# A change to a kernel

A Trainium2 kernel in Tile. Each change is traced through the code before it is run; then its result is given, and at the end why.

## The inputs

From the reference program:

~~~python
D_MODEL = 1024
BATCH = 1
SEQ = 512
DEPTH = 2
GRID_W = 64
CTX_LEN = 256
Q_BLOCK = 128
ROPE_THETA = 10000.0
EPS = 1e-6
N_MOD = 6
N_BRANCH = 3
CONV_DIM = 512
CONV_WIDTH = 31
MLA_HEADS = 8
MLA_Q_RANK = 384
MLA_KV_RANK = 256
MLA_NOPE = 64
MLA_ROPE = 32
MLA_V = 64
MLA_QK = MLA_NOPE + MLA_ROPE
GQA_HEADS = 8
GQA_KV_HEADS = 2
GQA_HEAD_DIM = 64
GQA_GROUP = GQA_HEADS // GQA_KV_HEADS
D_FF = 2816
FFN_CONV_WIDTH = 3
MLA_SCALE = MLA_QK ** -0.5
GQA_SCALE = GQA_HEAD_DIM ** -0.5
SECTION_WIDTHS = (2 * CONV_DIM, MLA_Q_RANK, MLA_KV_RANK, MLA_ROPE,
                  GQA_HEADS * GQA_HEAD_DIM, GQA_KV_HEADS * GQA_HEAD_DIM, GQA_KV_HEADS * GQA_HEAD_DIM,
                  N_BRANCH * D_MODEL)
IN_COLS = 2 * CONV_DIM + MLA_Q_RANK + MLA_KV_RANK + MLA_ROPE + (GQA_HEADS + 2 * GQA_KV_HEADS) * GQA_HEAD_DIM + N_BRANCH * D_MODEL
kernel_name = 'hybrid_conv_mla_gqa_dit_trunk'
~~~

The reference program's inputs, by name, type and shape:

~~~text
x: float32 [1, 512, 1024]
c: float32 [1, 1024]
ctx: float32 [1, 256, 1024]
c_ctx: float32 [1024]
w_mod: float32 [2, 1024, 6144]
b_mod: float32 [2, 6144]
g_norm1: float32 [2, 1024]
g_norm2: float32 [2, 1024]
w_in: float32 [2, 1024, 5536]
b_gate: float32 [2, 3072]
conv_dw_w: float32 [2, 31, 512]
conv_dw_b: float32 [2, 512]
conv_ln_g: float32 [2, 512]
conv_ln_b: float32 [2, 512]
w_conv_out: float32 [2, 512, 1024]
g_q_a: float32 [2, 384]
w_q_b: float32 [2, 384, 768]
g_kv_a: float32 [2, 256]
w_kv_b: float32 [2, 256, 1024]
g_mla_q: float32 [2, 96]
g_mla_k: float32 [2, 96]
w_mla_o: float32 [2, 512, 1024]
g_gqa_q: float32 [2, 64]
g_gqa_k: float32 [2, 64]
w_gqa_o: float32 [2, 512, 1024]
w_out: float32 [2, 1024, 1024]
w_up: float32 [2, 1024, 5632]
ffn_dw_w: float32 [2, 3, 5632]
ffn_dw_b: float32 [2, 5632]
w_down: float32 [2, 2816, 1024]
~~~

## The kernel

This version passes the check below. Parts that the changes do not touch are left out, as marked.

~~~python
from collections import deque
from contextlib import ExitStack
import concourse.bass as bass
import concourse.tile as tile
from concourse import mybir
from concourse._compat import with_exitstack
F32 = mybir.dt.float32
F32R = mybir.dt.float32r
I32 = mybir.dt.int32
AF = mybir.ActivationFunctionType
ALU = mybir.AluOpType
AX = mybir.AxisListType
L, D, NX, NCTX = 2, 1024, 512, 256
T = NX + NCTX
KD = D // 128
CW, CD = 31, 512
NH = 8
QK, NOPE, ROPE = 96, 64, 32
DFF = 2816
KF = DFF // 128
GROUPS = [6, 6, 5, 5]
EPS = 1e-6
MLA_SCALE = QK ** -0.5
GQA_SCALE = NOPE ** -0.5
RAW_BUFS, SPLIT_BUFS, BIG_BUFS, HALF_BUFS = 4, 4, 42, 11
LAG = 4
DVE_HI, DVE_LO = (0,), (5,)
V_BMOD, V_GN1, V_GN2, V_BG = 0, 48, 56, 64
V_CW, V_CB, V_LG, V_LB = 88, 212, 216, 220
V_GQA, V_GKVA, V_FW, V_FB, V_N = 224, 227, 229, 361, 405
G_MQ, G_MK, G_GQ, G_GK = 0, 96, 192, 256
XS, CS = (0, NX, 0), (NX, NCTX, 1)
XA, XB = (0, NX // 2, 0), (NX // 2, NX // 2, 0)
class Step:
    def __init__(self, blocks, fn, budget):
        self.blocks, self.fn, self.budget = blocks, fn, budget
class Feeder:
    def __init__(self, blocks, load, split):
        self.blocks, self.load, self.split = blocks, load, split
        self.n_load = self.n_split = self.n_take = self.n_done = 0
        self.raw, self.ready = {}, {}
        self.hold = 0
    def feed(self):
        moved = True
        while moved:
# ... lines 46 to 50 left out
            if self.n_split < self.n_load:
                if not self.blocks[self.n_split][2]:
                    self.n_split += 1
                    moved = True
# ... lines 55 to 58 left out
    def take(self, n):
        self.feed()
        r = []
        for i in range(self.n_take, self.n_take + n):
            r.append(self.ready[i] if self.blocks[i][2] else self.raw[i])
        self.n_take += n
        return r
    def release(self):
        if self.n_done < self.n_take:
            i = self.n_done
            (self.ready if self.blocks[i][2] else self.raw).pop(i)
            self.n_done += 1
            self.feed()
@with_exitstack
def trunk_kernel(ctx: ExitStack, tc: tile.TileContext, x_t, ctx_t, cc, vec, grow, ident, rope,
# ... lines 74 to 76 left out
    def nm(s):
        uid[0] += 1
        return f"{s}_{uid[0]}"
    const = ctx.enter_context(tc.tile_pool(name="const", bufs=1))
    rawp = ctx.enter_context(tc.tile_pool(name="rawp", bufs=RAW_BUFS))
    hip = ctx.enter_context(tc.tile_pool(name="hip", bufs=SPLIT_BUFS))
    lop = ctx.enter_context(tc.tile_pool(name="lop", bufs=SPLIT_BUFS))
    bigp = ctx.enter_context(tc.tile_pool(name="bigp", bufs=BIG_BUFS))
    pp = ctx.enter_context(tc.tile_pool(name="pp", bufs=HALF_BUFS))
    smp = ctx.enter_context(tc.tile_pool(name="smp", bufs=12))
    psp = ctx.enter_context(tc.tile_pool(name="psp", bufs=8, space=bass.MemoryType.PSUM))
    drp = ctx.enter_context(tc.tile_pool(name="drp", bufs=1, space=bass.MemoryType.DRAM))
    ctx.enter_context(tc.manual_schedule())
    def big(s, dt=F32):
        return bigp.tile([128, T], dt, tag="big", name=nm(s))
    def half(s, dt=F32):
        return pp.tile([128, 512], dt, tag="half", name=nm(s))
    def small(s):
        return smp.tile([128, 48], F32, tag="sm", name=nm(s))
    def psum(s):
        return psp.tile([128, 512], F32, tag="ps", name=nm(s))
    def dram(s, shape, dt=F32):
        return drp.tile(shape, dt, name=nm(s))
# ... lines 100 to 102 left out
    V, P = nc.vector, nc.gpsimd
    def cpA(o, i, scale=1.0):
        act(out=o, in_=i, func=AF.Copy, scale=scale)
    def cpV(o, i):
        V.tensor_copy(out=o, in_=i)
    def tt(e, o, a, b, op):
        e.tensor_tensor(out=o, in0=a, in1=b, op=op)
    def stt(o, a, s, b, op0, op1):
        V.scalar_tensor_tensor(out=o, in0=a, scalar=s, in1=b, op0=op0, op1=op1)
    def f(ap):
        return ap.bitcast(F32)
    def warm(func):
        act(out=small("warm")[:, 0:1], in_=ones[:, 0:1], func=func)
    idn = const.tile([128, 128], F32, name="idn")
    ones = const.tile([128, 128], F32, name="ones")
    cs = const.tile([128, KD, 32], F32, name="cs")
    vct = const.tile([128, V_N], F32, name="vct")
    vm = [const.tile([128, V_BG], F32, name=f"vm{l}") for l in range(L)]
    gg = const.tile([128, 320], F32, name="gg")
    mods = [const.tile([128, 48, 2], F32, name=f"mods{l}") for l in range(L)]
    am = [[const.tile([128, KD, 2], F32, name=f"am{l}{i}") for i in range(2)] for l in range(L)]
    mxs = [const.tile([128, 128], F32, name=f"mxs{i}") for i in range(2)]
    kr = const.tile([128, 6, ROPE], F32, name="kr")
    cct = const.tile([128, KD, 2], F32, name="cct")
# ... lines 127 to 133 left out
    def add(blocks, fn, budget=(0, 0)):
        steps.append(Step(blocks, fn, budget))
    def W(ap, n):
        return (ap, n, True)
    def R(ap, n):
        return (ap, n, False)
    def wload(blk):
        ap, n, _ = blk
        r = rawp.tile([128, 1024], F32, tag="raw", name=nm("raw"))
        dma(r[:, 0:n], ap)
        return r
    def wsplit(blk, r):
        n = blk[1]
        hi = hip.tile([128, 1024], F32R, tag="hi", name=nm("hi"))
        lo = lop.tile([128, 1024], F32R, tag="lo", name=nm("lo"))
        cpA(hi[:, 0:n], r[:, 0:n])
        tt(V, lo[:, 0:n], r[:, 0:n], f(hi[:, 0:n]), ALU.subtract)
        return hi, lo
    feeder = Feeder([], wload, wsplit)
    bgq, cvq = deque(), deque()
    def pump(bv, bp):
        while bgq and bv > 0:
            x = bgq.popleft()
            if x is None:
                break
            x[1]()
            bv -= x[0]
        while cvq and bp > 0:
            c, fn = cvq.popleft()
            fn()
            bp -= c
    def gemm(pss, wts, acts, kts=None):
        n = len(wts)
        for k in (range(n) if kts is None else kts):
            (wh, wl), (ah, al) = wts[k], acts[k]
            for j, (w, a) in enumerate(((wh, ah), (wh, al), (wl, ah))):
                for p, (c0, cn, _) in pss:
                    mm(p[:, 0:cn], lhsT=w, rhs=a[:, c0:c0 + cn],
                       start=(k == 0 and j == 0), stop=(k == n - 1 and j == 2))
    def ktiles(b, k0, n, m=128):
        hi, lo = b
        return [(hi[:, (k0 + k) * m:(k0 + k + 1) * m], lo[:, (k0 + k) * m:(k0 + k + 1) * m]) for k in range(n)]
    def rsqrt_parts(z, n):
        def start():
            v = z["v"]
            y, z["t"], h = small("rsy"), small("rst"), small("rsh")
            z["y"], z["h"] = y, h
            V.tensor_scalar(y[:, :n].bitcast(I32), v[:, :n].bitcast(I32), 1, None, op0=ALU.logical_shift_right)
            V.tensor_scalar(y[:, :n].bitcast(I32), y[:, :n].bitcast(I32), -1.0, float(0x5F3759DF),
                            op0=ALU.mult, op1=ALU.add)
            V.tensor_scalar(h[:, :n], v[:, :n], -0.5, None, op0=ALU.mult)
        def newton():
            y, t, h = z["y"], z["t"], z["h"]
            tt(V, t[:, :n], y[:, :n], y[:, :n], ALU.mult)
            tt(V, t[:, :n], t[:, :n], h[:, :n], ALU.mult)
            stt(y[:, :n], t[:, :n], 1.5, y[:, :n], ALU.add, ALU.mult)
        return [(0.6, start)] + [(0.8, newton)] * 3
    def rsqrt(v, n):
        z = {"v": v}
        for _, p in rsqrt_parts(z, n):
            p()
        return z["y"]
    def colsum(acc, t0, nt):
        p = psum("cs")
        for t in range(nt):
            mm(p[:, t:t + 1], lhsT=acc[:, (t0 + t) * 128:(t0 + t + 1) * 128], rhs=ones[:, 0:1], start=True, stop=True)
        return p
    def rstd(p, nt, d):
        v = small("rsv")
        V.tensor_scalar(v[:, :nt], p[:, :nt], 1.0 / d, EPS, op0=ALU.mult, op1=ALU.add)
        return rsqrt(v, nt)
    def bcast(o, r, t0, nt):
        for s0 in range(0, nt, 4):
            p = psum("bc")
            n = min(4, nt - s0)
            for t in range(n):
                mm(p[:, t * 128:(t + 1) * 128], lhsT=r[:, s0 + t:s0 + t + 1].to_broadcast([128, 128]),
                   rhs=idn[:], start=True, stop=True)
            cpA(o[:, (t0 + s0) * 128:(t0 + s0 + n) * 128], p[:, 0:n * 128])
    class SumSq:
        def __init__(self):
            self.acc, self.seen = big("ssq"), set()
        def add(self, srcs):
            fresh = [s for s in srcs if s[1] not in self.seen]
            rest = [s for s in srcs if s[1] in self.seen]
            for s, c0, n in fresh:
                act(out=self.acc[:, c0:c0 + n], in_=s, func=AF.Square)
                self.seen.add(c0)
            if rest:
                sq = big("sq")
                for s, c0, n in rest:
                    act(out=sq[:, c0:c0 + n], in_=s, func=AF.Square)
                    tt(V, self.acc[:, c0:c0 + n], self.acc[:, c0:c0 + n], sq[:, c0:c0 + n], ALU.add)
    class Norm:
        def __init__(self, l, which, X, chunks):
            self.l, self.which, self.X, self.chunks = l, which, X, chunks
            self.ss, self.r, self.rb, self.H = SumSq(), {}, None, None
        def square(self, k, cis):
            self.ss.add([(self.X[k][:, c0:c0 + n], c0, n) for c0, n, _ in (self.chunks[i] for i in cis)])
        def sums(self, ci):
            c0, n, _ = self.chunks[ci]
            self.r[ci] = rstd(colsum(self.ss.acc, c0 // 128, n // 128), n // 128, D)
        def spread(self, ci):
            c0, n, _ = self.chunks[ci]
            if self.rb is None:
                self.rb = big("rb")
            bcast(self.rb, self.r[ci], c0 // 128, n // 128)
# ... lines 241 to 260 left out
    def first_quad(b, norm, tiles, done):
        H = norm.H
        ws = [ktiles(x, 0, KD) for x in b]
        late = len(norm.chunks) > 1 and 1 not in norm.r
        for ci, ch in enumerate(norm.chunks):
            ps = [[(p, s) for p, s in t if s == ch] for t in tiles]
# ... lines 267 to 324 left out
    def bg_step(n=1):
        for _ in range(n):
            if bg:
                mod_step(*bg.pop(0))
    st = {}
# ... lines 330 to 349 left out
    def setup_sq(_):
        for k in range(KD):
            st["n1"].square(k, [0, 1])
    def setup_norm(_):
        for ci in range(2):
            st["n1"].sums(ci)
    def setup_norm2(_):
        for ci in range(2):
            st["n1"].spread(ci)
    def layer(l):
# ... lines 360 to 367 left out
        def vcol(o):
            return vv[:, o:o + 1]
        def gain_load(_):
            if l > 0:
                dma(vct[:], vec[l])
            else:
                st["n1"].apply(0)
                st["n1"].apply(1)
        add([], gain_load)
        def late_loads(_):
            dma(gg[:], grow[l:l + 1, :].to_broadcast([128, 320]))
            tt(V, gg[:, G_MQ:G_MQ + NOPE], gg[:, G_MQ:G_MQ + NOPE], gg[:, G_MK:G_MK + NOPE], ALU.mult)
            st["rp"] = big("rp")
            dma(st["rp"][:], rope)
            if l == 0:
                dma(vm[1][:], vec[1, :, 0:V_BG])
        def glu_g(j, pg):
            sg = big("sg")
            for p, s in pg:
                act(out=sg[:, s[0]:s[0] + s[1]], in_=p[:, 0:s[1]], func=AF.Sigmoid)
            st["sg"] = sg
# ... lines 389 to 397 left out
                def fn():
                    d = i - CW // 2
                    w = vcol(V_CW + j * CW + i)
                    tmp = big("ct") if onpool else None
                    for s in qseg:
                        a0, a1 = s[0] + max(0, -d), s[0] + s[1] - max(0, d)
                        if tmp is None:
                            stt(acc[:, a0:a1], y[:, a0 + d:a1 + d], w, acc[:, a0:a1], ALU.mult, ALU.add)
                        else:
                            cpA(tmp[:, a0:a1], y[:, a0 + d:a1 + d], w)
                            tt(P, acc[:, a0:a1], acc[:, a0:a1], tmp[:, a0:a1], ALU.add)
# ... lines 409 to 412 left out
        def glu0(b):
            n1 = st["n1"]
            tiles = [[(psum("gl"), s) for s in qseg] for _ in range(4)]
            def done(i):
                (glu_a if i % 2 else glu_g)(i // 2, tiles[i])
            first_quad(b, n1, tiles, done)
            st["H"] = n1.H
            st.pop("n1")
            st.pop("X")
        add([W(w_a[l, i], 1024) for i in range(4)], glu0)
        for j in range(2, 4):
            def gfn(b, j=j):
                pg = [(psum("gg"), s) for s in qseg]
                gemm(pg, ktiles(b[0], 0, KD), st["H"])
                glu_g(j, pg)
            def afn(b, j=j):
                pa = [(psum("ga"), s) for s in qseg]
                gemm(pa, ktiles(b[0], 0, KD), st["H"])
                glu_a(j, pa)
# ... lines 432 to 454 left out
        def tok(wsrc, nb, kper, ncols, nt, evac, pre=None, tb=None):
            acc = {}
            for bi in range(nb):
                def fn(b, bi=bi):
                    H = st["H"]
# ... lines 460 to 477 left out
        def lat_rstd():
            st["rqa"] = rstd(colsum(st.pop("qass").acc, 0, nq), nq, 384)
            st["rkva"] = rstd(colsum(st.pop("kvass").acc, 0, 6), 6, 256)
        def kkv_evac(t, p):
            if t == 0:
                st["gt"] = [big("gt") for _ in range(6)]
            c = cpV if t == 5 else cpA
            c(kr[:, t, :], p[:, 0:32])
            c(st["gt"][t][:, 512:768], p[:, 32:288])
        def gq_evac(t, p):
            (cpA if t % 2 else cpV)(st["gt"][t][:, 0:512], p[:])
# ... lines 489 to 491 left out
        def rope_kr():
            rp = st["rp"].rearrange("p (t c) -> p t c", c=192)
            q4, tmp = ROPE // 4, half("rt")
            tv = tmp[:, 0:4 * ROPE].rearrange("p (t a b e) -> p t a b e", t=4, a=2, b=2)
            v = kr[:, 0:4, :]
            v5 = v.rearrange("p t (a b e) -> p t a b e", a=2, b=2)
            s5 = rp[:, :, ROPE:2 * ROPE].rearrange("p t (a b e) -> p t a b e", a=2, b=2)
            for a in range(2):
                for bb in range(2):
                    tt(P, tv[:, :, a, bb, :], v5[:, :, a, 1 - bb, :], s5[:, :, a, bb, :], ALU.mult)
            tt(P, v, v, rp[:, :, 0:ROPE], ALU.mult)
            tt(P, v, v, tmp[:, 0:4 * ROPE].rearrange("p (t e) -> p t e", t=4), ALU.add)
# ... lines 504 to 518 left out
        def head_ss(view, nh, hd, dst):
            sq = half("hs") if nh * hd <= 512 else big("hs")
            sv = sq[:, 0:nh * hd].rearrange("p (h e) -> p h e", h=nh)
            act(out=sv, in_=view, func=AF.Square)
            V.tensor_reduce(out=dst, in_=sv, axis=AX.X, op=ALU.add)
        def qproj(b):
            qa = st["qa"]
            Q = [big("qm") for _ in range(nq)]
# ... lines 527 to 544 left out
            def a(t):
                def fn():
                    if t == 0:
                        ss[0] = small("qss")
                    head_ss(st["Q"][t].rearrange("p (h e) -> p h e", h=8), 8, QK, ss[0][:, t * 8:t * 8 + 8])
                return fn
            def b():
                r3 = small("rqb")
                cpV(r3[:, 0:n].rearrange("p (t h) -> p t h", h=8),
                    st["rqa"][:, 0:nq].unsqueeze(2).to_broadcast([128, nq, 8]))
                v = small("qv")
                tt(V, v[:, :n], ss[0][:, :n], r3[:, :n], ALU.mult)
                tt(V, v[:, :n], v[:, :n], r3[:, :n], ALU.mult)
                V.tensor_scalar(v[:, :n], v[:, :n], 1.0 / QK, EPS, op0=ALU.mult, op1=ALU.add)
                y[0] = rsqrt(v, n)
                tt(V, y[0][:, :n], y[0][:, :n], r3[:, :n], ALU.mult)
            def c(t):
                def fn():
                    qv = st["Q"][t].rearrange("p (h e) -> p h e", h=8)
                    for h in range(8):
                        stt(qv[:, h, :], qv[:, h, :], y[0][:, t * 8 + h:t * 8 + h + 1], gg[:, G_MQ:G_MQ + QK],
                            ALU.mult, ALU.mult)
                    if t < 4:
                        rope_tok(V, qv[:, :, NOPE:QK], 8, ROPE, t, 0)
                return fn
# ... lines 570 to 577 left out
                def view(t, c0=c0, nh=nh):
                    return st["gt"][t][:, c0:c0 + nh * 64].rearrange("p (h e) -> p h e", h=nh)
                def a(t, nh=nh, ss=ss, view=view):
                    def fn():
                        if t == 0:
                            ss[0] = small("gss")
                        head_ss(view(t), nh, 64, ss[0][:, t * nh:(t + 1) * nh])
                    return fn
                def b(n=n, ss=ss, y=y):
                    v = small("gv")
                    V.tensor_scalar(v[:, :n], ss[0][:, :n], 1.0 / 64, EPS, op0=ALU.mult, op1=ALU.add)
                    y[0] = rsqrt(v, n)
                def c(t, nh=nh, g0=g0, y=y, view=view):
                    def fn():
                        qv = view(t)
                        for h in range(nh):
                            stt(qv[:, h, :], qv[:, h, :], y[0][:, t * nh + h:t * nh + h + 1], gg[:, g0:g0 + 64],
                                ALU.mult, ALU.mult)
                        if t < 4:
                            rope_tok(V, qv, nh, 64, t, 64)
                    return fn
# ... lines 599 to 620 left out
            def a():
                t0, t1 = big("la"), big("lb")
                tt(V, t0[:, :nT], acc[0][:, :nT], acc[3][:, :nT], ALU.add)
                tt(V, t1[:, :nT], acc[1][:, :nT], acc[2][:, :nT], ALU.add)
                tt(V, t0[:, :nT], t0[:, :nT], t1[:, :nT], ALU.add)
                z["s"] = t0
            def b():
                z["pm"] = [(psum("mu"), s) for s in qseg]
                for p, s in z["pm"]:
                    mm(p[:, 0:s[1]], lhsT=ones[:], rhs=z["s"][:, s[0]:s[0] + s[1]], start=True, stop=True)
                z["ss"] = SumSq()
            def c(j):
                def fn():
                    for p, s in z["pm"]:
                        cc_ = slice(s[0], s[0] + s[1])
                        stt(acc[j][:, cc_], p[:, 0:s[1]], -1.0 / CD, acc[j][:, cc_], ALU.mult, ALU.add)
                    z["ss"].add([(acc[j][:, s[0]:s[0] + s[1]], s[0], s[1]) for s in qseg])
                return fn
            def d():
                z["r"] = rstd(colsum(z["ss"].acc, 0, nq), nq, CD)
            def e():
                z["rb"] = big("lrb")
                bcast(z["rb"], z["r"], 0, nq)
            def g(j):
                def fn():
                    a_, sg = acc[j], [half("lsg") for _ in qseg]
                    hi, lo = big("ch", F32R), big("cl", F32R)
                    stt(a_[:, :nT], a_[:, :nT], vcol(V_LG + j), z["rb"][:, :nT], ALU.mult, ALU.mult)
                    for (c0, n, i), t in zip(qseg, sg):
                        act(out=t[:, 0:n], in_=a_[:, c0:c0 + n], func=AF.Sigmoid, bias=vcol(V_LB + j))
                        stt(a_[:, c0:c0 + n], a_[:, c0:c0 + n], vcol(V_LB + j), t[:, 0:n], ALU.add, ALU.mult)
                    cpA(hi[:, :nT], a_[:, :nT])
                    tt(P, lo[:, :nT], a_[:, :nT], f(hi[:, :nT]), ALU.subtract)
                    z["o", j] = hi, lo
                return fn
            def spill(j):
                def fn():
                    for i, t in enumerate(z.pop(("o", j))):
                        dma(cv_d[l][j][i][:, :nT], f(t[:, :nT]))
                return fn
# ... lines 661 to 673 left out
        def gate_spill():
            for d, o in st.get("gs", []):
                dma(d, o)
            st["gs"] = []
        def gate(i):
            br, m = i % 3, i // 3
            def fn(b):
                gate_spill()
                pz = [(psum("gt"), s) for s in qseg]
                gemm(pz, ktiles(b[0], 0, KD), st["H"])
                for p, s in pz:
                    o = half("go")
                    act(out=o[:, 0:s[1]], in_=p[:, 0:s[1]], func=AF.Sigmoid, bias=vcol(V_BG + br * KD + m))
                    st["gs"].append((gate_d[l][m][br][:, s[0]:s[0] + s[1]], o[:, 0:s[1]]))
                if not (bgq or cvq or st.get("ln")):
                    st["ln"] = True
                    ln_start(None)
# ... lines 691 to 695 left out
        def attn_pre(_):
            st.pop("H"), st.pop("ln")
            gate_spill()
        add([], attn_pre)
        def kvproj(b):
            A = Attention()
# ... lines 702 to 705 left out
            K = [big("km") for _ in range(6)]
            VT = []
            for t in range(6):
# ... lines 709 to 727 left out
                stt(vc_[:, o:o + 320].rearrange("p (h e) -> p h e", e=64), p3[:, 3:8, :], r[:, t:t + 1],
                    f(v3[:, 3:8, 0:64]), ALU.mult, ALU.subtract)
                VT.append((va, vc_, o))
                A.prologue(t + 1)
            st["K"], st["VT"] = K, VT
            k_post()
        add([W(w_kvb[l, k], 1024) for k in range(2)], kvproj)
# ... lines 735 to 737 left out
            def a(t):
                def fn():
                    if t == 0:
                        z["ss"] = small("kss")
                    head_ss(K[t].rearrange("p (h e) -> p h e", h=8)[:, :, 0:NOPE], 8, NOPE,
                            z["ss"][:, t * 8:t * 8 + 8])
                return fn
            def b():
                sr, sq = small("krs"), half("krq")
                z["sr"] = sr
                sv = sq[:, 0:192].rearrange("p (t e) -> p t e", t=6)
                act(out=sv, in_=kr[:], func=AF.Square)
                V.tensor_reduce(out=sr[:, 0:6], in_=sv, axis=AX.X, op=ALU.add)
                tt(P, kr[:], kr[:], gg[:, G_MK + NOPE:G_MK + QK].unsqueeze(1).to_broadcast([128, 6, ROPE]), ALU.mult)
                rope_kr()
                st.pop("rp")
            def b1():
                r3, s3, v = small("rkb"), small("skb"), small("kv")
                z["r3"], z["v"], sr = r3, v, z["sr"]
                cpV(r3[:].rearrange("p (t h) -> p t h", h=8), r[:, 0:6].unsqueeze(2).to_broadcast([128, 6, 8]))
                cpV(s3[:].rearrange("p (t h) -> p t h", h=8), sr[:, 0:6].unsqueeze(2).to_broadcast([128, 6, 8]))
                tt(V, v[:], z["ss"][:], r3[:], ALU.mult)
                tt(V, v[:], v[:], r3[:], ALU.mult)
                tt(V, v[:], v[:], s3[:], ALU.add)
                V.tensor_scalar(v[:], v[:], 1.0 / QK, EPS, op0=ALU.mult, op1=ALU.add)
            def b2():
                z["yr"] = small("kyr")
                tt(V, z["yr"][:], z["y"][:], z["r3"][:], ALU.mult)
            def c(t):
                def fn():
                    kv = K[t].rearrange("p (h e) -> p h e", h=8)
                    tt(P, kv[:, :, 0:NOPE], kv[:, :, 0:NOPE],
                       z["yr"][:, t * 8:t * 8 + 8].unsqueeze(2).to_broadcast([128, 8, NOPE]), ALU.mult)
                    tt(P, kv[:, :, NOPE:QK], kr[:, t, :].unsqueeze(1).to_broadcast([128, 8, ROPE]),
                       z["y"][:, t * 8:t * 8 + 8].unsqueeze(2).to_broadcast([128, 8, ROPE]), ALU.mult)
                return fn
# ... lines 774 to 776 left out
        def transp(dst, src, t0, n, rows):
            p = psum("tp")
            for i in range(n):
                nc.tensor.transpose(p[0:rows, i * 128:(i + 1) * 128], src(t0 + i), idn[:])
            dst(p, slice(t0 * 128, (t0 + n) * 128), n * 128)
# ... lines 782 to 795 left out
            def mcat(self, x):
                mx = mxs[0 if x else 1]
                n = 4 if x else 2
                mv = mx.rearrange("p (a b) -> p a b", b=32)[:, 0:n, 0]
                m3 = self.m2[:, 0:2 * n].rearrange("p (a b) -> p a b", b=2)
                if x:
                    tt(V, mv, m3[:, :, 0], m3[:, :, 1], ALU.max)
                else:
                    cpV(mv, m3[:, :, 0])
            def fin(self, x):
                mx = mxs[0 if x else 1]
                p = psum("mt")
                nc.tensor.transpose(p[:, 0:128], mx[:], idn[:])
                for i in range(4 if x else 2):
                    c0 = (0 if x else 512) + i * 128
                    cpA(self.mrow(slice(c0, c0 + 128)), p[32 * i:32 * i + 1, 0:128], -1.0)
        class GHead(Head):
            scale = GQA_SCALE
            def __init__(self, h):
                self.idx = self.h = h
                self.kv = h // 4
            def trans_a(self):
                h, kv = self.h, self.kv
                if h % 4 == 0:
                    kk, kl = big("kk", F32R), big("kl", F32R)
                    def ksrc(t):
                        return st["gt"][t][:, 512 + 64 * kv:576 + 64 * kv]
                    def kdst(p, c, n):
                        cpA(kk[0:64, c], p[0:64, 0:n])
                        tt(V, kl[0:64, c], p[0:64, 0:n], f(kk[0:64, c]), ALU.subtract)
                        cpV(kk[64:128, c], f(kk[0:64, c]))
                    transp(kdst, ksrc, 0, 4, 64)
                    transp(kdst, ksrc, 4, 2, 64)
                    dma(f(kl[64:65, :]), ones_d)
                    st["gk"] = kk, kl
                self.kk, self.kl = st["gk"]
            def trans_b(self):
                h = self.h
                qs, q2 = big("qs", F32R), big("q2", F32R)
                self.qs, self.q2 = qs, q2
                def src(t):
                    return st["gt"][t][:, 64 * h:64 * h + 64]
                def dst(p, c, n):
                    cpA(qs[0:64, c], p[0:64, 0:n])
                    tt(V, qs[64:128, c], p[0:64, 0:n], f(qs[0:64, c]), ALU.subtract)
                    cpV(q2[0:64, c], f(qs[0:64, c]))
                transp(dst, src, 0, 4, 64)
                if not last:
                    transp(dst, src, 4, 2, 64)
            def maxq(self, t):
                return self.qs[:, t * 128:(t + 1) * 128], self.kk
            def mrow(self, c):
                return self.q2[64:65, c]
            def passes(self, kc, qc):
                return ((self.kk[:, kc], self.qs[:, qc]), (self.kl[0:65, kc], self.q2[0:65, qc]))
            def v(self, t):
                a, o = st["vg"][t]
                kv = self.kv
                return a[:, o + 65 * kv:o + 65 * kv + 65], a[:, o + 130 + 64 * kv:o + 194 + 64 * kv]
        class MHead(Head):
            scale = MLA_SCALE
            def __init__(self, h):
                self.idx, self.h = h + 8, h
            def mk(self, srct, hi, lo, nt):
                def src(t):
                    return srct[t][:, self.h * QK:(self.h + 1) * QK]
                def dst(p, c, n):
                    cpA(hi[0:QK, c], p[0:QK, 0:n])
                    tt(V, lo[0:QK, c], p[0:QK, 0:n], f(hi[0:QK, c]), ALU.subtract)
                transp(dst, src, 0, 4, QK)
                if nt > 4:
                    transp(dst, src, 4, 2, QK)
            def trans_a(self):
                self.kh, self.kl = big("kh", F32R), big("kl", F32R)
                dma(f(self.kh[96:97, :]), ones_d)
                self.mk(st["K"], self.kh, self.kl, 6)
            def trans_b(self):
                self.qh, self.ql = big("qh", F32R), big("ql", F32R)
                self.mk(st["Q"], self.qh, self.ql, nq)
            def maxq(self, t):
                return self.qh[0:QK, t * 128:(t + 1) * 128], self.kh[0:QK, :]
            def mrow(self, c):
                return self.qh[96:97, c]
            def passes(self, kc, qc):
                return ((self.kh[0:QK, kc], self.ql[0:QK, qc]), (self.kl[0:QK, kc], self.qh[0:QK, qc]),
                        (self.kh[0:97, kc], self.qh[0:97, qc]))
            def v(self, t):
                va, vc_, o = st["VT"][t]
                h = self.h
                lo = va[:, 520 + 64 * h:584 + 64 * h] if h < 3 else vc_[:, o + 64 * (h - 3):o + 64 * (h - 2)]
                return va[:, 65 * h:65 * h + 65], lo
        class Attention:
            def __init__(self):
                self.heads = [GHead(h) for h in range(8)] + [MHead(h) for h in range(8)]
                self.units = [(t, True) for t in range(6)] + ([] if last else [(4, False)])
                self.U, self.rc, self.rb, self.pr = {}, {}, {}, None
                self.o = {}
                self.fast = (14, 15)
                st["om"] = []
            def prologue(self, i):
                hd = self.heads[0]
                if i == 0:
                    warm(AF.Exp)
                    hd.trans_a()
                    hd.trans_b()
                elif i == 2:
                    for t in range(4):
                        hd.max_rows(t)
                    self.heads[1].trans_a()
                    self.heads[1].trans_b()
                elif i == 5:
                    hd.fin(True)
            def score(self, hd, u):
                t, x = u
                p = psum("st")
                if x:
                    ops = hd.passes(slice(t * 128, t * 128 + 128), slice(0, 512))
                    for i, (a, b) in enumerate(ops):
                        mm(p[:], lhsT=a, rhs=b, start=(i == 0), stop=(i == len(ops) - 1))
                else:
                    for e in range(2):
                        ops = hd.passes(slice((4 + e) * 128, (5 + e) * 128), slice(512, 768))
                        for i, (a, b) in enumerate(ops):
                            mm(p[:, e * 256:(e + 1) * 256], lhsT=a, rhs=b, start=(i == 0), stop=(i == len(ops) - 1))
                e, hi, lo = half("pe"), half("ph", F32R), half("pl", F32R)
                act(out=e[:], in_=p[:], func=AF.Exp, scale=hd.scale)
                if t not in DVE_HI:
                    act(out=hi[:], in_=p[:], func=AF.Exp, scale=hd.scale)
                return e, hi, lo
            def low(self, u, pr):
                t, x = u
                e, hi, lo = pr
                if t in DVE_HI:
                    cpV(hi[:], e[:])
                tt(V if t in DVE_LO else P, lo[:], e[:], f(hi[:]), ALU.subtract)
            def pv(self, hd, u, pr):
                t, x = u
                _, hi, lo = pr
                h = hd.idx
                if x:
                    if t == 0:
                        self.U[h] = big("u")
                        self.o[0] = psum("ox")
                    o = self.o[0]
                    vh, vl = hd.v(t)
                    mm(o[0:65, :], lhsT=vh, rhs=hi[:], start=(t == 0), stop=False)
                    mm(o[0:64, :], lhsT=vl, rhs=hi[:], start=False, stop=False)
                    mm(o[0:65, :], lhsT=vh, rhs=lo[:], start=False, stop=(t == 5))
                    if t == 5:
                        cpV(self.U[h][0:65, 0:512], o[0:65, :])
                else:
                    o = psum("oc")
                    for e in range(2):
                        vh, vl = hd.v(4 + e)
                        c = slice(e * 256, (e + 1) * 256)
                        mm(o[0:65, 0:256], lhsT=vh, rhs=hi[:, c], start=(e == 0), stop=False)
                        mm(o[0:64, 0:256], lhsT=vl, rhs=hi[:, c], start=False, stop=False)
                        mm(o[0:65, 0:256], lhsT=vh, rhs=lo[:, c], start=False, stop=(e == 1))
                    cpV(self.U[h][0:65, 512:768], o[0:65, 0:256])
                if u == self.units[-1] and h not in self.fast:
                    self.norm1(h)
            def norm1(self, h):
                sd, w = s_d[l][h], nT // 128
                dma(sd[0:1, :nT], self.U[h][64:65, :nT])
                self.rc[h] = small("rc")
                dma(self.rc[h][:, 0:w], sd[0, :nT].rearrange("(p w) -> p w", w=w))
            def norm2(self, h):
                sd, w, r = s_d[l][h], nT // 128, self.rc.pop(h)
                V.reciprocal(r[:, 0:w], r[:, 0:w])
                dma(sd[1, :nT].rearrange("(p w) -> p w", w=w), r[:, 0:w])
                self.rb[h] = big("rb")
                dma(self.rb[h][0:64, :nT], sd[1:2, :nT].to_broadcast([64, nT]))
            def quick_a(self, h):
                p, r = psum("nt"), small("qr")
                n = nT // 128
                for t in range(n):
                    mm(p[:, t:t + 1], lhsT=self.U[h][64:65, t * 128:(t + 1) * 128], rhs=ones[64:65, 0:1],
                       start=True, stop=True)
                V.reciprocal(r[:, 0:n], p[:, 0:n])
                self.rc[h] = r
            def quick_b(self, h):
                o, u, r = 64 * (h % 2), self.U.pop(h), self.rc.pop(h)
                if h % 2 == 0:
                    self.pr = u
                for c0, n, _ in qseg:
                    p = psum("nb")
                    for t in range(n // 128):
                        w = c0 // 128 + t
                        mm(p[0:64, t * 128:(t + 1) * 128], lhsT=r[:, w:w + 1].to_broadcast([128, 64]), rhs=idn[:],
                           start=True, stop=True)
                    tt(V, self.pr[o:o + 64, c0:c0 + n], u[0:64, c0:c0 + n], p[0:64, 0:n], ALU.mult)
            def norm3(self, h):
                o, u = 64 * (h % 2), self.U.pop(h)
                if h % 2 == 0:
                    self.pr = u
                tt(V, self.pr[o:o + 64, :nT], u[0:64, :nT], self.rb.pop(h)[0:64, :nT], ALU.mult)
            def norm4(self, h):
                if h % 2 == 0:
                    return
                j, pr = h // 2, self.pr
                hi, lo = big("oh", F32R), big("ol", F32R)
                cpV(hi[:, :nT], pr[:, :nT])
                tt(V, lo[:, :nT], pr[:, :nT], f(hi[:, :nT]), ALU.subtract)
                if h < 8:
                    dma(og_d[l][j][0][:, :nT], f(hi[:, :nT]))
                    dma(og_d[l][j][1][:, :nT], f(lo[:, :nT]))
                else:
                    st["om"].append((hi, lo))
            def reload(self, n):
                q = st.setdefault("rl", [(k, d, j, i) for k, d in (("cvo", cv_d), ("ogo", og_d)) for j in range(4)
                                         for i in range(2)])
                for _ in range(min(n, len(q))):
                    k, d, j, i = q.pop(0)
                    t = big("rel", F32R)
                    dma(f(t[:, :nT]), d[l][j][i][:, :nT])
                    lst = st.setdefault(k, [])
                    if i == 0:
                        lst.append([t])
                    else:
                        lst[-1].append(t)
                if not q:
                    st.pop("rl")
            def run(self, _):
                nu = len(self.units)
                seq = [(h, i) for h in range(16) for i in range(nu)]
                prs = {}
                for g in range(len(seq) + LAG):
                    h, i = seq[g] if g < len(seq) else (16, g - len(seq))
                    hd = self.heads[h] if h < 16 else None
                    nx = self.heads[h + 1] if h + 1 < 16 else None
                    if nx and i == nu - 1:
                        nx.fin(True)
                    if hd:
                        prs[g] = self.score(hd, self.units[i])
                    if g >= LAG:
                        ph, pi = seq[g - LAG]
                        self.pv(self.heads[ph], self.units[pi], prs.pop(g - LAG))
                    n2 = self.heads[h + 2] if h + 2 < 16 else None
                    if nx:
                        if i < 4:
                            nx.max_rows(i)
                    if n2 and i == nu - 3:
                        n2.trans_a()
                    if n2 and i == nu - 2:
                        n2.trans_b()
                    if hd and not last:
                        if i == 0:
                            hd.max_rows(4)
                        if i == 1:
                            hd.max_rows(5)
                        if i == 3:
                            hd.fin(False)
                    if hd:
                        self.low(self.units[i], prs[g])
                    if 2 <= h < 16:
                        if last and i == 0:
                            self.norm2(h - 2)
                        if i == (3 if last else 2):
                            self.norm3(h - 2)
                        if i == (4 if last else 3):
                            self.norm4(h - 2)
                    if not last and 1 <= h < 15 and i == nu - 1:
                        self.norm2(h - 1)
                    if h < 6 and i in (1, 3, 5):
                        pump(0.5, 0)
                    if h == 6 and i == 0:
                        while bgq:
                            pump(1e9, 0)
                    if h == 8 and i == LAG:
                        for k in ("gt", "vg", "gk"):
                            st.pop(k)
                    if h == 14 and i == 1:
                        st.pop("Q"), st.pop("K")
                    if (h == 14 and i >= 2) or h == 15:
                        self.reload(2)
                    if h == 15 and i == nu - 2:
                        self.quick_a(14)
                    if h == 15 and i == nu - 1:
                        self.quick_b(14)
                    if h == 16 and i == 1:
                        gates_a(0)
                        gates_b(0)
                st.pop("VT")
                self.heads = None
        add([], lambda b: st["A"].run(b))
        def gates_a(m):
            r = {}
            for br in (0, 2):
                r[br, 0] = half("gx")
                dma(r[br, 0][:], gate_d[l][m][br][:, 0:512])
            if not last:
                t = half("gc")
                for i, br in enumerate((0, 2)):
                    r[br, 1] = t[:, i * 256:(i + 1) * 256]
                    dma(r[br, 1], gate_d[l][m][br][:, 512:768])
            st["ga", m] = r
        def gates_b(m):
            r = {(1, 0): half("gx")}
            dma(r[1, 0][:], gate_d[l][m][1][:, 0:512])
            if not last:
                r[1, 1] = half("gc")
                dma(r[1, 1][:, 0:256], gate_d[l][m][1][:, 512:768])
            st["gb", m] = r
        def merge_a(m):
            def fn(b):
                if m == 0:
                    st["mg"] = []
                if m + 1 < KD:
                    gates_a(m + 1)
                if m > 0:
                    gates_b(m)
                g = st.pop(("ga", m))
                tot = big("mt")
                for i, (br, acts) in enumerate(((0, st["cvo"]), (2, st["ogo"]))):
                    pss = [(psum("bx"), s) for s in qseg]
                    gemm(pss, ktiles(b[0], 4 * i, 4), acts)
                    if (m, i) == (0, 0):
                        st["A"].quick_a(15)
                    tmp = tot if i == 0 else big("mu")
                    for p, s in pss:
                        c = slice(s[0], s[0] + s[1])
                        tt(V, tmp[:, c], p[:, 0:s[1]], g[br, s[2]][:, 0:s[1]], ALU.mult)
                tt(P, tot[:, :nT], tmp[:, :nT], tot[:, :nT], ALU.add)
                st["tot", m] = tot
                if m == KD - 1:
                    st.pop("cvo"), st.pop("ogo")
            add([W(w_br[l, m, :, 0:1024], 1024)], fn)
        def merge_b(m):
            def fn(b):
                g = st.pop(("gb", m))
                tot, tmp = st.pop(("tot", m)), big("mu")
                pss = [(psum("bx"), s) for s in qseg]
                gemm(pss, ktiles(b[0], 0, 4), st["om"])
                hi, lo = big("mh", F32R), big("ml", F32R)
                for p, s in pss:
                    c = slice(s[0], s[0] + s[1])
                    tt(V, tmp[:, c], p[:, 0:s[1]], g[1, s[2]][:, 0:s[1]], ALU.mult)
                    tt(V, tot[:, c], tmp[:, c], tot[:, c], ALU.add)
                    cpA(hi[:, c], tot[:, c])
                    tt(V if m == 7 else P, lo[:, c], tot[:, c], f(hi[:, c]), ALU.subtract)
                st["mg"].append((hi, lo))
                if m >= KD - 2:
                    X = st.setdefault("X", [])
                    for k in range(4 * (m - KD + 2), 4 * (m - KD + 3)):
                        t = big("x")
                        if l == 0:
                            dma(t[:, 0:NX], x_t[k * 128:(k + 1) * 128, :])
                            dma(t[:, NX:T], ctx_t[k * 128:(k + 1) * 128, :])
                        else:
                            dma(t[:, :nT], x_d[k][:, :nT])
                        X.append(t)
                if m == 0:
                    warm(AF.Silu)
                if m == KD - 1:
                    st.pop("om")
                    st["nn"] = Norm(l, 1, st["X"], n2seg)
            add([W(w_br[l, m, :, 1024:1536], 512)], fn)
        def tail_a(_):
            st["A"].quick_b(15)
            st["A"].norm4(15)
            st.pop("A")
        merge_a(0)
        add([], tail_a)
        merge_a(1)
        for m in range(KD):
            merge_b(m)
            if m + 2 < KD:
                merge_a(m + 2)
        def update(m, pss, gcol):
            for p, s in pss:
                c = slice(s[0], s[0] + s[1])
                x = st["X"][m]
                stt(x[:, c], p[:, 0:s[1]], mods[l][:, gcol + m, s[2]:s[2] + 1], x[:, c], ALU.mult, ALU.add)
        def project(wsrc, nk, key, gcol, norm, segs, after, on_end):
            def pair(m):
                def fn(b):
                    acts = st[key][:nk]
                    pz = [[(psum("pz"), s) for s in qseg] for _ in range(2)]
                    ws = [ktiles(b[i], 0, nk) for i in range(2)]
                    for i in range(2):
                        gemm(pz[i], ws[i], acts, range(nk - 1))
                    for i in range(2):
                        gemm(pz[i], ws[i], acts, [nk - 1])
                        feeder.release()
                        update(m + i, pz[i], gcol)
                        if norm:
                            st[norm].square(m + i, [0, 1])
                        after(m + i)
                    if m + 2 == KD:
                        on_end()
                add([W(wsrc(m + i), nk * 128) for i in range(2)], fn)
            def quad(m):
                def fn(b):
                    acts = st[key][:nk]
                    ws = [ktiles(b[i], 0, nk) for i in range(4)]
                    N = st[norm]
                    for ci, s in enumerate(segs):
                        for i in range(4):
                            pz = [(psum("pz"), s)]
                            gemm(pz, ws[i], acts)
                            update(m + i, pz, gcol)
                            N.square(m + i, [ci])
                            if ci == 1:
                                after(m + i)
                                if i == 0:
                                    N.sums(0)
                                if i == 1:
                                    N.spread(0)
                                    N.apply(0, range(2))
                                if i == 2:
                                    N.apply(0, range(2, 4))
                                if i == 3:
                                    N.apply(0, range(4, KD))
                                feeder.release()
                    on_end()
                add([W(wsrc(m + i), nk * 128) for i in range(4)], fn)
            if norm:
                pair(0)
                pair(2)
                quad(4)
            else:
                for m in range(0, KD, 2):
                    pair(m)
        def end_o():
            st.pop("mg")
            st["G"] = []
        project(lambda m: w_o[l, m], KD, "mg", 16, "nn", n2seg, lambda m: None, end_o)
        def ffn_half(j, i, pz):
            acc = big("fc")
            o = V_FW + 3 * (j + i * KF)
            for p, s in pz:
                c = slice(s[0], s[0] + s[1])
                act(out=acc[:, c], in_=p[:, 0:s[1]], func=AF.Identity, scale=vcol(o + 1), bias=vcol(V_FB + j + i * KF))
            for p, s in pz:
                c0, n = s[0], s[1]
                stt(acc[:, c0 + 1:c0 + n], p[:, 0:n - 1], vcol(o), acc[:, c0 + 1:c0 + n], ALU.mult, ALU.add)
            for p, s in pz:
                c0, n = s[0], s[1]
                stt(acc[:, c0:c0 + n - 1], p[:, 1:n], vcol(o + 2), acc[:, c0:c0 + n - 1], ALU.mult, ALU.add)
            return acc
        def ffn_g(j, pz):
            acc = ffn_half(j, 1, pz)
            act(out=acc[:, :nT], in_=acc[:, :nT], func=AF.Silu)
            st["fg"] = acc
        def ffn_a(j, pz):
            acc, g = ffn_half(j, 0, pz), st.pop("fg")
            tt(V, acc[:, :nT], acc[:, :nT], g[:, :nT], ALU.mult)
            hi, lo = big("gh", F32R), big("gl", F32R)
            cpA(hi[:, :nT], acc[:, :nT])
            tt(P, lo[:, :nT], acc[:, :nT], f(hi[:, :nT]), ALU.subtract)
            st["G"].append((hi, lo))
        def up(j):
            if j == 0:
                def fn(b):
                    n2 = st["nn"]
                    tiles, full = [], []
                    for i in range(4):
                        if last:
                            p = psum("up")
                            tiles.append([(p[:, s[0]:s[0] + s[1]], s) for s in n2seg])
                            full.append([(p, XS)])
                        else:
                            full.append([(psum("up"), s) for s in qseg])
                            tiles.append(full[-1])
                    def done(i):
                        (ffn_a if i % 2 else ffn_g)(i // 2, full[i])
                    first_quad(b, n2, tiles, done)
                    st["H2"] = n2.H
                    st.pop("nn")
                add([W(w_up[l, i], 1024) for i in range(4)], fn)
            elif j > 1:
                def one(i):
                    def fn(b):
                        pz = [(psum("up"), s) for s in qseg]
                        gemm(pz, ktiles(b[0], 0, KD), st["H2"])
                        (ffn_a if i else ffn_g)(j, pz)
                    add([W(w_up[l, 2 * j + i], 1024)], fn, (1, 0))
                one(0)
                one(1)
                bg_step()
        j0 = done = 0
        for gi, gn in enumerate(GROUPS):
            end = gi == len(GROUPS) - 1
# ... lines 1279 to 1281 left out
            def after_d(m, end=end):
                x = st["X"][m]
                if end and last:
                    dma(out[m * 128:(m + 1) * 128, :], x[:, :NX])
                elif end:
                    dma(x_d[m][:], x[:])
            def end_d(gn=gn, end=end):
                del st["G"][:gn]
            if end:
                def ending(_):
                    st.pop("H2")
                    if not last:
                        warm(AF.Sigmoid)
                        st["n1"] = Norm(1, 0, st["X"], aseg)
                add([], ending)
            project(lambda m, j0=j0, gn=gn: w_dn[l, m, :, j0 * 128:(j0 + gn) * 128], gn, "G", 40,
                    "n1" if end and not last else None, aseg, after_d, end_d)
            j0 += gn
    add([], setup)
# ... lines 1301 to 1321 left out
    def kt(w, k, n):
        l = w.shape[0]
        return w.reshape(l, k, 128, n // 128, 128).transpose(0, 3, 2, 1, 4).reshape(l, n // 128, 128, k * 128)
    def pk(v, k):
        return v.reshape(L, k, 128).transpose(0, 2, 1)
# ... lines 1327 to 1371 left out
_ORDER = ["x_t", "ctx_t", "cc", "vec", "grow", "ident", "rope", "w_mod", "w_a", "w_gq", "w_kkv", "w_gate",
          "w_qb", "w_kvb", "w_br", "w_o", "w_up", "w_dn"]
def kernel(**inputs):
# ... lines 1375 to 1382 left out
    for name in _ORDER:
        a = prepared[name]
        arrays[f"in_{name}_dram"] = a
        args.append(nc.dram_tensor(f"in_{name}_dram", a.shape, _mybir.dt.from_np(a.dtype), kind="ExternalInput").ap())
    args.append(nc.dram_tensor("out_0_dram", (D, NX), _mybir.dt.from_np(_np.dtype("float32")), kind="ExternalOutput").ap())
# ... lines 1388 to 1393 left out
~~~

## The check

Each version is built for the chip and then run in the instruction-level simulator with its race detector on. The run must end, and the outputs must be finite and agree with the reference within bounds. A version can fail by a data race, a semaphore race, a deadlock, NaN or inf, wrong values, a read of memory that it has not written, or a refusal by the build. The simulator fills memory that was never written with NaN and refuses most reads of bytes that still belong to an earlier tile. Tile gives a tile its slot at its first write; tiles of one tag take their slots in the order in which the code first writes them, while other ready work may be reordered; a deadlock over slots is found when the kernel is built.

## Change 1, to the kernel above

~~~diff
--- before.py
+++ after.py
@@ -1066,8 +1066,8 @@
                             st.pop(k)
                     if h == 14 and i == 1:
                         st.pop("Q"), st.pop("K")
-                    if (h == 14 and i >= 2) or h == 15:
-                        self.reload(2)
+                    if (9 <= h < 14 and i in (2, 4)) or (h == 14 and i >= 2) or h == 15:
+                        self.reload(1)
                     if h == 15 and i == nu - 2:
                         self.quick_a(14)
                     if h == 15 and i == nu - 1:
~~~

### Trace

1. The diff has one hunk, inside `Attention.run`. `self.reload(2)` becomes `self.reload(1)`, and its condition gains `9 <= h < 14 and i in (2, 4)`. It touches pool tag `big` (42 slots, tiles named "rel"), the DMA reads of `cv_d` and `og_d`, and the list `st["rl"]` with `st["cvo"]` and `st["ogo"]`.

2. Are the DRAM sources written before the earlier reads? `og_d[l][j]` is written by `norm4(h)` for odd h < 8, the last being `norm4(7)` at h = 9, i = 3 (layer 0). The first ogo entry is the ninth of the queue. At one entry per call, two calls per head from h = 9, it is read at h = 13, i = 2. The spills of cv sit in the background queue, and `while bgq: pump(1e9, 0)` at h = 6 empties that. Both writes precede their reads in program order, so Tile's dependencies order them. This closes.

3. How many entries are taken? The queue has 2 * 4 * 2 = 16. Layer 0 has nu = 7. Old calls: h = 14, i = 2..6 gives 5, and h = 15 gives 7, so 12 calls of 2 = 24 entries. After 16, `st.pop("rl")` runs and the next call's `setdefault` builds a fresh list. The 8 extras are the cvo entries again, and exactly the 8 ogo entries remain for layer 1. Layer 1 (nu = 6) takes 20: ogo 8, cvo 8, then ogo j = 0, 1 again. The first four of each list are in order, so the old count works.

4. New calls in layer 0: 5 * 2 + 12 = 22 entries, that is 16 plus cvo j = 0, 1, 2 again. Ten remain: cvo j = 3 and the ogo eight. Layer 1 has 10 + 4 + 6 = 20 calls. It takes those ten first, then a fresh list's cvo j = 0..3 and ogo j = 0. So `st["cvo"]` is [3, 0, 1, 2, 3]. `gemm(pss, ktiles(b[0], 4 * i, 4), acts)` pairs weight block k with acts[k], so blocks 0..3 meet tiles 3, 0, 1, 2. If the kernel gets that far, layer 1's convolution branch is wrong but finite.

5. Does the kernel build? The extra pressure is on `big`. Duplicates in the old code are never read, and head objects keep references to well over 42 tiles, so lifetime is counted by last access. The real rel tiles are read in `merge_a`, and stay live from their load.

6. Layer 0, h = 13, i = 2, at `cpV(self.U[h][0:65, 0:512], o[0:65, :])` in `pv` for head 12, unit 5 (LAG 4). Live tiles: K 6 (read by `trans_a` of head 15 at i = 4); Q 6 (nq taken as 6, read by `trans_b` at i = 5); VT 6 `va` plus 3 `vc_`, the offset `o` and 320 columns suggesting two per tile (allocation left out), 9; rel 8 from h = 9..12; om 2 from `norm4(9)`; heads 13 and 14, 4 each, 8; `pr` from head 10, 1; U[11] 1; rb[11] 1. The sum is 42. U[12] would be the 43rd.

7. Can anything free a slot? U[11] and rb[11] end with `norm3(11)`, which is on VectorE behind the blocked `cpV`, in the written order that `tc.manual_schedule()` fixes for every engine. `pr` ends with `norm4(11)`, also behind it. Head 13's tiles end at score unit 6.

8. Can score (13, 6) run first? Before it on TensorE stands `nx.fin(True)`, a transpose of `mx`. Its input comes from the row maxima of head 14, whose `mcat` uses VectorE after `max_rows(2)` and `max_rows(3)`, traced after the blocked copy (`max_rows` itself is left out; `mcat` is `tt(V, ...)`). TensorE takes matmuls in program order, so head 13's tiles stay. K and Q need head 15's transposes, whose destinations in tag `ps` likely need slots that VectorE work behind the blocked copy has to free. The rel tiles need the merge. A cycle closes.

9. Without the change the same point holds 43 - 8 = 35 tiles, and the old loads start at h = 14, i = 2, after K and Q are finished. Later points are worse: at h = 13, i = 4 head 15's first two tiles arrive with 9 rel tiles and K, Q still live, a demand of about 45.

10. Weighing: the slot cycle stops the build, ahead of any execution. Its margin at the first point is one tile and rests on the VT count of 9, but demand grows in the following steps. If the schedule slipped through, the shifted `cvo` list of step 4 would give wrong values in layer 1. The forecast is a deadlock over `big` slots, with wrong values as the second fault.

Verdict before the run: it deadlocks (chance of passing: 2 in 100).

### Result

The version deadlocked.

~~~text
DeadlockException: Deadlock detected!
Tile u_1510_6972 (needed by I-7107, InstTensorCopy from kernel.py::107) is waiting for a slot of tag 'big' of pool 'bigp' (bufs=42); all of that tag's slots are held by kh_1455_6790, kh_1512_6977, kl_1456_6791, kl_1513_6978, km_757_4519, km_758_4520, km_759_4521, km_760_4522, km_761_4523, km_762_4524, oh_1447_6772, ol_1448_6773, qh_1464_6820, qh_1521_7007, ql_1465_6821, ql_1522_7008, qm_406_2121, qm_407_2122, qm_408_2123, qm_409_2124, qm_410_2125, qm_411_2126, rb_1530_7046, rel_1321_6358, rel_1343_6428, rel_1380_6551, rel_1400_6615, rel_1437_6738, rel_1459_6806, rel_1496_6929, rel_1516_6993, u [cut]
Tile tp_1573_7171 (needed by I-7172, InstMatmult from kernel.py::780) is waiting for a slot of tag 'ps' of pool 'psp' (bufs=8); all of that tag's slots are held by mod_649_3866, mx_1551_7108, mx_1552_7111, mx_1560_7138, mx_1561_7141, oc_1558_7127, ox_1511_6973, ox_1570_7164.
If the tiles on a line above must be live at the same time, raise bufs= for their tag or give some of them another tag.
  line 1388, in kernel: with _tile.TileContext(nc) as tc:
~~~

## Trying a fix

Steps 6 to 8 found this cycle: u_1510_6972 is the U[12] that the copy needs, while eight rel tiles stand beside km, qm and both heads' tiles in the 42 big slots. Step 4's queue carry-over also needs mending. Tag ps is only the second line.

~~~diff
--- before.py
+++ after.py
@@ -892,4 +892,6 @@
                 self.o = {}
                 self.fast = (14, 15)
+                self.rl = [(k, d, j, i) for k, d in (("cvo", cv_d), ("ogo", og_d)) for j in range(4)
+                           for i in range(2)]
                 st["om"] = []
             def prologue(self, i):
@@ -1003,6 +1005,5 @@
                     st["om"].append((hi, lo))
             def reload(self, n):
-                q = st.setdefault("rl", [(k, d, j, i) for k, d in (("cvo", cv_d), ("ogo", og_d)) for j in range(4)
-                                         for i in range(2)])
+                q = self.rl
                 for _ in range(min(n, len(q))):
                     k, d, j, i = q.pop(0)
@@ -1014,6 +1015,4 @@
                     else:
                         lst[-1].append(t)
-                if not q:
-                    st.pop("rl")
             def run(self, _):
                 nu = len(self.units)
@@ -1067,5 +1066,5 @@
                     if h == 14 and i == 1:
                         st.pop("Q"), st.pop("K")
-                    if (9 <= h < 14 and i in (2, 4)) or (h == 14 and i >= 2) or h == 15:
+                    if (10 <= h < 13 and i == 2) or (h == 13 and i >= nu - 2) or h in (14, 15):
                         self.reload(1)
                     if h == 15 and i == nu - 2:
~~~

Three rel tiles precede the last Q and K transposes. Layer 0 then peaks at 38 + 3 = 41 big slots, at h = 13, i = 5; later loads use the slots that Q and K free. The calls number 19 in layer 0 and 17 in layer 1, enough for 16 entries each, and the queue of each Attention never refills. The risk is the one-slot margin, should a left-out line hold another big tile; the message's total supports the count. Chance of passing: 88 in 100.

The patched version passed the check.

The run confirms that the build no longer deadlocks and the outputs agree; the patched version was not run on a chip. It cures the fault, keeping one entry per call but only three calls before h = 13, i = nu - 2, so part of the early overlap is given up. The 41 rests partly on a left-out VT allocation. It also counts the six K tiles too long: their last reads are the `trans_a` transposes of head 15 at h = 13, i = 4, so i = 5 needs 35. With the same VT count, h = 12, i = 5 needs 37 + 3 = 40 in code order, where the tiles of heads 12, 13 and 14 are all live. Neither the queue hunks nor the new condition was run alone.

## Why change 1 failed

A tile takes its slot at its first write, in code order, so the tiles live at that point must leave one free unless their last uses can finish without it. The first half comes from the check's text; the second rests here on `tc.manual_schedule()`, under which every engine issues its instructions in the order written. Before the change, no reload began until head 15's transposes had read Q and K, which left room for `u`.

On a chip. The build stops while the instructions are being ordered, so no program exists and nothing reaches a chip.

The trace in hindsight. Steps 6 to 8 decided it, and the message confirms the tile, the instruction and the eight rel. Its 31 printed holders plus two u and nine value tiles give the 42. Six qm tiles settle the assumed nq. The nine VT tiles rested on left-out allocation; the cut list fits them without printing them. Step 8 also leaned on left-out `max_rows`; the four mx tiles support it, and the reported TensorE block is a `transp` matmul, earlier than the `fin` that step named.

The second fault, `cvo` as [3, 0, 1, 2, 3] in layer 1, recounts correctly (22 calls, then 20), but no run showed it. The patched version lacks it: each `Attention` builds its own 16 entries and never refills them.

To carry over. When a prefetch into a shared tag is moved earlier, count the live tiles at each later first write, and check whether the releases that would free a slot are queued behind that write on the same engine. If the prefetch queue refills itself, recount its calls per layer.
